# Shortening the normalization paths of both layers and the final norm: direct first h blocks, finer broadcast waits, three-part square sums, early output transposes

A Trainium2 kernel in raw Bass, reviewed for correctness before it was run.

## The reference

~~~python
import jax, jax.numpy as jnp
from jax import lax
import numpy as np
D_MODEL = 1024
BATCH = 1
SEQ = 1024
DEPTH = 2
LRU_WIDTH = D_MODEL
LRU_HEADS = 8
LRU_HEAD_DIM = LRU_WIDTH // LRU_HEADS
LRU_CONV = 4
LRU_C = 8.0
SC_WIDTH = D_MODEL
SC_HEADS = 8
SC_CONV = 3
POOL_WIDTH = 2 * D_MODEL
POOL_WINDOWS = (2, 4, 8, 16)
POOL_GROUPS = len(POOL_WINDOWS)
POOL_GROUP_DIM = POOL_WIDTH // POOL_GROUPS
EVEN_IN = 2 * LRU_WIDTH + 4 * SC_WIDTH
EVEN_SPLITS = (LRU_WIDTH, 2 * LRU_WIDTH, 2 * LRU_WIDTH + SC_WIDTH,
               2 * LRU_WIDTH + 2 * SC_WIDTH, 2 * LRU_WIDTH + 3 * SC_WIDTH)
N_EVEN = (DEPTH + 1) // 2
N_ODD = DEPTH // 2
EPS = 1e-6
kernel_name = "hybrid_rglru_shortconv_pool_adaln"
def rmsnorm(x, g):
    xf = x.astype(jnp.float32)
    y = xf * lax.rsqrt(jnp.mean(xf * xf, axis=-1, keepdims=True) + EPS)
    return (y * g.astype(jnp.float32)).astype(x.dtype)
def causal_dwconv(x, w, b=None):
    k_width = w.shape[0]
    s = x.shape[1]
    xp = jnp.pad(x, ((0, 0), (k_width - 1, 0), (0, 0)))
    y = xp[:, 0:s] * w[0]
    for k in range(1, k_width):
        y = y + xp[:, k:k + s] * w[k]
    if b is not None:
        y = y + b
    return y
def rg_lru(x, w_a, b_a, w_x, b_x, lam):
    bsz, s, width = x.shape
    xh = x.reshape(bsz, s, LRU_HEADS, LRU_HEAD_DIM)
    r = jax.nn.sigmoid(jnp.einsum('bshi,hij->bshj', xh, w_a).reshape(bsz, s, width) + b_a)
    i = jax.nn.sigmoid(jnp.einsum('bshi,hij->bshj', xh, w_x).reshape(bsz, s, width) + b_x)
    log_a = -LRU_C * r.astype(jnp.float32) * jax.nn.softplus(-lam.astype(jnp.float32))
    a = jnp.exp(log_a)
    mult = jnp.sqrt(-jnp.expm1(2.0 * log_a))
    reset = (jnp.arange(s) == 0)[None, :, None]
    mult = jnp.where(reset, jnp.ones_like(mult), mult)
    u = mult * (i.astype(jnp.float32) * x.astype(jnp.float32))
    def combine(left, right):
        a_l, b_l = left
        a_r, b_r = right
        return a_l * a_r, a_r * b_l + b_r
    _, h = lax.associative_scan(combine, (a, u), axis=1)
    return h.astype(x.dtype)
def causal_window_mean(x, window):
    s = x.shape[1]
    cs = jnp.cumsum(x.astype(jnp.float32), axis=1)
    lag = jnp.pad(cs, ((0, 0), (window, 0), (0, 0)))[:, :s]
    count = jnp.minimum(jnp.arange(1, s + 1), window).astype(jnp.float32)[None, :, None]
    return ((cs - lag) / count).astype(x.dtype)
def even_mixer(h, w_in, conv_w, conv_b, w_a, b_a, w_x, b_x, lam, sc_conv_w, w_out):
    proj = h @ w_in
    xa, ga, gb_post, gc_pre, v, gb = jnp.split(proj, EVEN_SPLITS, axis=-1)
    ya = rg_lru(causal_dwconv(xa, conv_w, conv_b), w_a, b_a, w_x, b_x, lam)
    yb = gb_post * causal_dwconv(gc_pre * v, sc_conv_w)
    y = jnp.concatenate([ya * jax.nn.silu(ga), yb * jax.nn.silu(gb)], axis=-1)
    return y @ w_out
def odd_mixer(h, w_in, w_grp, b_grp, scale, w_out):
    bsz, s, _ = h.shape
    proj = h @ w_in
    v, g = jnp.split(proj, 2, axis=-1)
    vg = v.reshape(bsz, s, POOL_GROUPS, POOL_GROUP_DIM)
    pooled = jnp.stack([causal_window_mean(vg[:, :, k], POOL_WINDOWS[k])
                        for k in range(POOL_GROUPS)], axis=2)
    mixed = jnp.einsum('bsgc,gcd->bsgd', pooled - vg, w_grp).reshape(bsz, s, POOL_WIDTH) + b_grp
    y = mixed * scale * jax.nn.silu(g)
    return y @ w_out
def setup_inputs(seed: int = 0) -> dict:
    key = jax.random.key(seed)
    ks = jax.random.split(key, 21)
    f32 = jnp.float32
    nrm = lambda k, shape, s: jax.random.normal(k, shape, f32) * s
    d = D_MODEL
    u = jax.random.uniform(ks[12], (N_EVEN, LRU_WIDTH), f32, minval=0.9, maxval=0.999)
    return {
        "x": nrm(ks[0], (BATCH, SEQ, d), 1.0),
        "c": nrm(ks[1], (BATCH, d), 1.0),
        "norm_g": 1.0 + nrm(ks[2], (DEPTH, d), 0.05),
        "mod_w": nrm(ks[3], (DEPTH, d, 3 * d), 0.5 * d ** -0.5),
        "mod_b": nrm(ks[4], (DEPTH, 3 * d), 0.02),
        "hy_w_in": nrm(ks[5], (N_EVEN, d, EVEN_IN), d ** -0.5),
        "hy_conv_w": nrm(ks[6], (N_EVEN, LRU_CONV, LRU_WIDTH), LRU_CONV ** -0.5),
        "hy_conv_b": nrm(ks[7], (N_EVEN, LRU_WIDTH), 0.02),
        "lru_w_a": nrm(ks[8], (N_EVEN, LRU_HEADS, LRU_HEAD_DIM, LRU_HEAD_DIM), LRU_HEAD_DIM ** -0.5),
        "lru_b_a": nrm(ks[9], (N_EVEN, LRU_WIDTH), 0.02),
        "lru_w_x": nrm(ks[10], (N_EVEN, LRU_HEADS, LRU_HEAD_DIM, LRU_HEAD_DIM), LRU_HEAD_DIM ** -0.5),
        "lru_b_x": nrm(ks[11], (N_EVEN, LRU_WIDTH), 0.02),
        "lru_lambda": jnp.log(u) - jnp.log1p(-u),
        "sc_conv_w": nrm(ks[13], (N_EVEN, SC_CONV, SC_WIDTH), SC_CONV ** -0.5),
        "hy_w_out": nrm(ks[14], (N_EVEN, LRU_WIDTH + SC_WIDTH, d), (LRU_WIDTH + SC_WIDTH) ** -0.5),
        "pool_w_in": nrm(ks[15], (N_ODD, d, 2 * POOL_WIDTH), d ** -0.5),
        "pool_w_grp": nrm(ks[16], (N_ODD, POOL_GROUPS, POOL_GROUP_DIM, POOL_GROUP_DIM), POOL_GROUP_DIM ** -0.5),
        "pool_b_grp": nrm(ks[17], (N_ODD, POOL_WIDTH), 0.02),
        "pool_scale": 1.0 + nrm(ks[18], (N_ODD, POOL_WIDTH), 0.1),
        "pool_w_out": nrm(ks[19], (N_ODD, POOL_WIDTH, d), POOL_WIDTH ** -0.5),
        "final_g": 1.0 + nrm(ks[20], (d,), 0.05),
    }
def reference(x, c, norm_g, mod_w, mod_b, hy_w_in, hy_conv_w, hy_conv_b, lru_w_a, lru_b_a,
              lru_w_x, lru_b_x, lru_lambda, sc_conv_w, hy_w_out, pool_w_in, pool_w_grp,
              pool_b_grp, pool_scale, pool_w_out, final_g):
    c_act = jax.nn.silu(c)
    for layer in range(DEPTH):
        mod = c_act @ mod_w[layer] + mod_b[layer]
        shift, scale, gate = jnp.split(mod, 3, axis=-1)
        h = rmsnorm(x, norm_g[layer]) * (1.0 + scale[:, None, :]) + shift[:, None, :]
        if layer % 2 == 0:
            e = layer // 2
            y = even_mixer(h, hy_w_in[e], hy_conv_w[e], hy_conv_b[e], lru_w_a[e], lru_b_a[e],
                           lru_w_x[e], lru_b_x[e], lru_lambda[e], sc_conv_w[e], hy_w_out[e])
        else:
            o = layer // 2
            y = odd_mixer(h, pool_w_in[o], pool_w_grp[o], pool_b_grp[o], pool_scale[o], pool_w_out[o])
        x = x + gate[:, None, :] * y
    return rmsnorm(x, final_g)
_drawn_inputs = setup_inputs
def setup_inputs(seed=0):
    import zlib
    import numpy as np
    out = dict(_drawn_inputs(seed))
    spreads = {}
    factors = {'hy_conv_b': 7.742,
     'lru_b_a': 64.0,
     'lru_b_x': 44.723,
     'pool_b_grp': 8.0,
     'pool_scale': 2.941}
    for name, (base, spread) in spreads.items():
        noise = np.random.default_rng([zlib.crc32(name.encode()), seed]).standard_normal(out[name].shape)
        drawn = base * np.exp(spread * noise) if base else spread * noise
        out[name] = __import__('jax').numpy.asarray(drawn.astype(out[name].dtype))
    for name, factor in factors.items():
        out[name] = (out[name] * factor).astype(out[name].dtype)
    return out
~~~

## The kernel before

This version passed the check below.

Parts that the change does not touch are left out, as marked.

~~~python
from contextlib import ExitStack
import concourse.bass as bass
from concourse import mybir
F32 = mybir.dt.float32
F32R = mybir.dt.float32r
ALU = mybir.AluOpType
ACT = mybir.ActivationFunctionType
P = 128
SLOTS = 4
RAW = 2
HALF = 512
EPS = 1e-6
LRU_C = 8.0
TINY = 2.0 ** -110
WINDOWS = (2, 4, 8, 16)
PAD = max(WINDOWS)
ROWS_A = (("norm_g", 16), ("mod_b", 48), ("conv_w", 32), ("conv_b", 8), ("b_a", 8), ("b_x", 8), ("lam", 8))
ROWS_B = (("sc_w", 24), ("pool_b", 16), ("pool_scale", 16), ("final_g", 8))
COL = {}
for _name, _n in ROWS_A + ROWS_B:
    COL[_name] = sum(COL[k][1] for k in COL), _n
COL = {k: v[0] for k, v in COL.items()}
NCOL = sum(n for _, n in ROWS_A + ROWS_B)
# ... lines 24 to 46 left out
def build(nc, x, c, norm_g, mod_w, mod_b, hy_w_in, hy_conv_w, hy_conv_b, lru_w_a, lru_b_a, lru_w_x, lru_b_x,
          lru_lambda, sc_conv_w, hy_w_out, pool_w_in, pool_w_grp, pool_b_grp, pool_scale, pool_w_out, final_g, out):
    S, D = x.shape[1:]
    KB = D // P
    SB = S // P
    NH = S // HALF
    HEADS = lru_w_a.shape[1]
    GROUPS = len(WINDOWS)
    GB = pool_w_grp.shape[2] // P
    NMOD = 3 * D
    assert S == D == 1024 and KB == HEADS == 8 and GB == 4 and lru_w_a.shape[2] == P
    J_C, J_XT = 0, 1
    J_VEC = J_XT + SB
# ... lines 60 to 70 left out
    J_OUT = J_STAT2 + 1
# ... lines 72 to 85 left out
    with ExitStack() as ctx:
        def sb(name, shape, dt=F32, stack=ctx):
            return stack.enter_context(nc.sbuf_tensor(name, shape, dt))
        def sem(name):
            return ctx.enter_context(nc.semaphore(name))
# ... lines 91 to 141 left out
        psum = ctx.enter_context(nc.psum_tensor("psum", [P, SLOTS, 1024], F32))
# ... lines 143 to 163 left out
        rstd_ready = sem("rstd_ready")
        xg_ready = sem("xg_ready")
        sq_ready = sem("sq_ready")
        ssq_added = sem("ssq_added")
        sd_ready = sem("sd_ready")
        diag0_ready = sem("diag0_ready")
        diag_ready = sem("diag_ready")
        xn_ready = sem("xn_ready")
        hx_ready = sem("hx_ready")
        hhi_ready = sem("hhi_ready")
        h_ready = sem("h_ready")
        modv_ready = sem("modv_ready")
        conv0 = sem("conv0")
        conv_tap = sem("conv_tap")
        xc_hi_ready = sem("xc_hi_ready")
        xc_ready = sem("xc_ready")
        sc0 = sem("sc0")
        sc_tap = sem("sc_tap")
        gx_done = sem("gx_done")
        th_ready = sem("th_ready")
# ... lines 184 to 209 left out
        def _(sp):
# ... lines 211 to 219 left out
            for b in range(SB):
                sp.dma_start(x_rows[:, b, :], x[0, b * P:(b + 1) * P, :]).then_inc(x_in[b], 16)
                if b:
                    parameter_rows(*params[b - 1])
            def stage_load(unit):
# ... lines 225 to 232 left out
                sp.dma_start(stage[:, unit % 4, :].rearrange("p (c n) -> p c n", c=2), src)\
                  .then_inc(stage_in[unit % 4], 16)
            def raw_load(at, src, blocks):
                sp.dma_start(raw[:, at, :].rearrange("p (k n) -> p k n", k=blocks), src).then_inc(raw_in[at], 16)
            hy_in = hy_w_in[0].rearrange("(k p) n -> p k n", p=P)
            pool_in = pool_w_in[0].rearrange("(k p) n -> p k n", p=P)
            def l0_loads(i, last, names=L0_UNITS):
                for name in names:
                    at, _, _, done = l0_unit(name, i)
# ... lines 242 to 275 left out
            l0_loads(HEADS - 1, True)
            def l1_loads(g, last):
                for name in L1_UNITS:
                    if last and name[-1] == "'":
# ... lines 280 to 290 left out
                    else:
                        raw_load(at, pool_w_out[0][bass.ds(g * (GB * P) + "ABCD".index(name[2]) * P, P), :]
                                 .rearrange("p (k n) -> p k n", k=1), 1)
            with sp.Fori(0, GROUPS - 1) as g:
                l1_loads(g, False)
            l1_loads(GROUPS - 1, True)
            for b in range(SB):
                j = Job(J_OUT + b)
                sp.wait_ge(evacuated[j.slot], j.read)
                sp.dma_start(out[0, b * P:(b + 1) * P, :], ob[:, b, :]).then_inc(out_done, 16)
            sp.wait_ge(out_done, 16 * SB)
        LAM_STEPS = 3
        CONSTS = 6
        @block.gpsimd
        def _(pool):
            nc.gpsimd.memset(ident[:, :], 0.0).then_inc(const_step, 1)
            nc.gpsimd.memset(ones[:, :], 1.0).then_inc(const_step, 1)
            nc.gpsimd.memset(cst[:, 0:1], EPS).then_inc(const_step, 1)
            nc.gpsimd.memset(cst[:, 1:2], TINY).then_inc(const_step, 1)
            nc.gpsimd.iota(pos[:, :], [[1, PAD]], base=1, channel_multiplier=0).then_inc(const_step, 1)
            pool.wait_ge(const_step, 5)
            nc.gpsimd.affine_select(out=ident[:, :], in_=ident[:, :], compare_op=ALU.not_equal, fill=1.0, base=0,
                                    pattern=[[-1, P]], channel_multiplier=1).then_inc(const_step, 1)
            nc.gpsimd.memset(mod_acc[:, 0:2 * D], 0.0).then_inc(stage_used, 1)
            pool.wait_ge(rstd_ready, 1)
            for b in range(SB):
                nc.gpsimd.tensor_scalar(diag0[:, b * P:(b + 1) * P], ident[:, :], rstd[:, 0, b:b + 1], None, ALU.mult)\
                  .then_inc(diag0_ready, 1)
            pool.wait_ge(evacuated[Job(J_BC0).slot], Job(J_BC0).read)
            for k in range(KB):
                nc.gpsimd.tensor_tensor(x_rows[:, k, :], xT[:, k, :], bc_sb, ALU.mult).then_inc(xn_ready, 1)
            pool.wait_ge(psum_full, Job(J_MOD0 + 1).full)
            nc.gpsimd.memset(mod_acc[:, :], 0.0).then_inc(mod_zero, 1)
        @block.scalar
        def _(act):
            def split_hi(dst, unit, n=1024, second=None):
                slot, landed, _, _ = unit
                act.wait_ge(raw_in[slot], landed)
                if second is not None:
                    act.wait_ge(gate_x_in, second)
                nc.scalar.activation(dst, raw[:, slot, 0:n], ACT.Copy).then_inc(hi_done, 1)
            def load_root():
                nc.scalar.activation(spare[:, :], cst[:, 0:1], ACT.Sqrt).then_inc(root_loaded, 1)
            def squares(k, turn, sq):
                if k >= 2:
                    act.wait_ge(ssq_added, (turn - 1) * (KB - 1) + k - 1)
                nc.scalar.activation(sq[k % 2], xT[:, k, :], ACT.Square).then_inc(sq_ready, 1)
            def root(turn, job):
                act.wait_ge(psum_full, job.full)
                nc.scalar.activation(sd[:, turn, :], psum[:, job.slot, 0:SB], ACT.Sqrt, scale=1.0 / D,
                                     bias=cst[:, 0:1]).then_inc(sd_ready, 1)
            def modulate(turn, hx):
                for k in range(KB):
                    if turn == 0 and k % (KB // 2) == 0:
                        act.wait_ge(modv_ready, 2 * k // KB + 1)
                    n = turn * KB + k
                    if turn and k == KB - 1:
                        act.wait_ge(evacuated[Job(J_BC1).slot], Job(J_BC1).read)
                    else:
                        act.wait_ge(xn_ready, n + 1)
                    nc.scalar.activation(hx[k % len(hx)], hx[k % len(hx)], ACT.Identity, scale=gsc[:, turn, k:k + 1],
                                         bias=modv[:, turn, k:k + 1]).then_inc(hx_ready, 1)
                    act.wait_ge(hx_ready, n + 1)
                    nc.scalar.activation(h_hi[:, k, :], hx[k % len(hx)], ACT.Copy).then_inc(hhi_ready, 1)
            act.wait_ge(evacuated[Job(J_C).slot], Job(J_C).read)
            nc.scalar.activation(ca[:, :], c_col[:, :], ACT.Sigmoid).then_inc(ca_sig, 1)
            act.wait_ge(const_step, CONSTS)
            load_root()
            for b in range(SB):
                act.wait_ge(x_in[b], 16)
                if b >= 2:
                    act.wait_ge(ss_ready, b - 1)
                nc.scalar.activation(y_hi[:, b % 2, :], x_rows[:, b, :], ACT.Square, accum_out=ss[:, b:b + 1])\
                  .then_inc(ss_ready, 1)
            act.wait_ge(ss_ready, SB)
            nc.scalar.activation(sd[:, 0, :], ss[:, :], ACT.Sqrt, scale=1.0 / D, bias=cst[:, 0:1]).then_inc(sd_ready, 1)
            split_hi(w_hi[:, 0, :], (0, 16, None, None))
            act.wait_ge(small, LAM_STEPS)
# ... lines 369 to 376 left out
            def l0(i, first):
# ... lines 378 to 386 left out
                nc.scalar.activation(XC, psum[:, job("xa").slot, :], ACT.Identity, scale=v("conv_w", 3 * HEADS + i),
                                     bias=v("conv_b", i)).then_inc(conv0, 1)
                split_hi(g_hi[:, :], l0_unit("G", i), 2 * P, 16 * (i + 1))
                act.wait_ge(evacuated[job("xa").slot], job("xa").read)
# ... lines 391 to 397 left out
                if not first:
                    act.wait_ge(y_ready, 2 * i)
                nc.scalar.activation(SC, Z, ACT.Copy, scale=v("sc_w", 2 * HEADS + i)).then_inc(sc0, 1)
                if first:
                    output_rows()
# ... lines 403 to 409 left out
                if first:
                    act.wait_ge(softplus_ready, 1)
                nc.scalar.activation(TH, R, ACT.Tanh, scale=c8[:, 0, bass.ds(i, 1)]).then_inc(th_ready, 1)
                nc.scalar.activation(A, R, ACT.Exp, scale=c8[:, 1, bass.ds(i, 1)]).then_inc(a_ready, 1)
                act.wait_ge(a_ready, i + 1)
                nc.scalar.activation(A2, A, ACT.Square).then_inc(a2_ready, 1)
                act.wait_ge(m2_done, i + 1)
                nc.scalar.activation(A2, TH, ACT.Sqrt, bias=cst[:, 1:2]).then_inc(m_ready, 1)
                if not first:
                    act.wait_ge(psum_full, job("O7").full)
# ... lines 420 to 442 left out
            modulate(1, [scr[:, 4 + n, :] for n in range(4)])
            def l1(g, first, last):
                def job(name):
                    return l1_job(name, g, first)
                def unit(name):
                    return l1_unit(name, g)
                def pair_y(n):
                    for m in range(2):
                        j = job(f"M{n + m}")
                        act.wait_ge(evacuated[j.slot], j.read)
                        nc.scalar.activation(y_hi[:, m, :], sg[:, m, :], ACT.Copy).then_inc(yhi_ready, 1)
                def gates(n):
                    j = job(f"G{n}")
                    act.wait_ge(ylo_ready, GB * g + (2 * HEADS + n - 1))
                    nc.scalar.activation(sg[:, n % 2, :], psum[:, j.slot, :], ACT.Sigmoid).then_inc(sg_ready, 1)
                for n in range(GB):
                    j = job(f"V{n}")
                    act.wait_ge(psum_full, j.full)
                    split_hi(w_hi[:, n % 2, :], unit(("V2", "V3", "G0", "G1")[n]))
                    if n or not first:
                        act.wait_ge(dlo_ready, GB * g + n)
                    nc.scalar.activation(vp[:, PAD:], psum[:, j.slot, :], ACT.Copy).then_inc(evacuated[j.slot], 1)
                    act.wait_ge(d_ready, GB * g + (n + 1))
                    nc.scalar.activation(d_hi[:, n, :], vp[:, PAD:], ACT.Copy).then_inc(dhi_ready, 1)
                if not first:
                    act.wait_ge(psum_full, job("Q7").full)
# ... lines 469 to 499 left out
            for k in range(KB):
# ... lines 501 to 503 left out
                squares(k, 2, (sg[:, 0, :], sg[:, 1, :]))
                nc.scalar.activation(xT[:, k, :], xT[:, k, :], ACT.Copy, scale=v("final_g", k)).then_inc(xg_ready, 1)
            root(2, Job(J_STAT2))
            act.wait_ge(evacuated[Job(J_STAT2).slot], Job(J_STAT2).read)
            for b in range(0, SB, 2):
                j = Job(J_OUT + b)
# ... lines 510 to 513 left out
        def _(dve):
            smalls = [0]
            def step(ins):
                smalls[0] += 1
                ins.then_inc(small, 1)
                dve.wait_ge(small, smalls[0])
            def split_lo(dst, hi, unit, n=1024):
                slot, _, done, _ = unit
                dve.wait_ge(hi_done, done)
                nc.vector.tensor_tensor(dst, raw[:, slot, 0:n], hi.bitcast(F32), ALU.subtract).then_inc(unit_done, 1)
            dve.wait_ge(psum_full, Job(J_C).full)
            nc.vector.tensor_copy(c_col[:, :], psum[:, J_C, 0:KB]).then_inc(evacuated[J_C], 1)
# ... lines 526 to 533 left out
            def add_unit(dst, src, k, signal):
                nc.vector.scalar_tensor_tensor(out=dst, in0=src, scalar=ca[:, bass.ds(k, 1)], in1=dst, op0=ALU.mult,
                                               op1=ALU.add).then_inc(signal, 1)
            def modulation(layer, blocks, job):
                lo, hi = blocks
                dve.wait_ge(psum_full, job.full)
                at = COL["mod_b"] + layer * 3 * KB
                nc.vector.tensor_tensor(modv[:, layer, lo:hi], psum[:, job.slot, 0:hi - lo],
                                        vec[:, at + lo:at + hi], ALU.add).then_inc(evacuated[job.slot], 1)
            def scale_norm(layer, job):
                dve.wait_ge(evacuated[job.slot], job.read)
                nc.vector.scalar_tensor_tensor(out=gsc[:, layer, :], in0=modv[:, layer, KB:2 * KB], scalar=1.0,
                                               in1=vec[:, COL["norm_g"] + layer * KB:COL["norm_g"] + (layer + 1) * KB],
                                               op0=ALU.add, op1=ALU.mult).then_inc(modv_ready, 1)
            def sum_squares(k, turn, sq, ssq):
                dve.wait_ge(sq_ready, (turn - 1) * KB + k + 1)
                if k == 0:
                    ins = nc.vector.tensor_copy(ssq, sq[0])
                else:
                    dve.wait_ge(ssq_added, (turn - 1) * (KB - 1) + k)
                    ins = nc.vector.tensor_tensor(ssq, ssq, sq[k % 2], ALU.add)
                ins.then_inc(ssq_added, 1)
            def inverse(turn, job):
                dve.wait_ge(sd_ready, turn + 1)
                done, value = (evacuated[job.slot], job.read) if job else (rstd_ready, 1)
                nc.vector.reciprocal(rstd[:, turn, :], sd[:, turn, :]).then_inc(done, 1)
                dve.wait_ge(done, value)
            def diagonals(turn, diag):
                for b in range(SB):
                    ins = nc.vector.tensor_scalar(diag[:, b * P:(b + 1) * P], ident[:, :], rstd[:, turn, b:b + 1], None,
                                                  ALU.mult)
                ins.then_inc(diag_ready, 1)
            def h_low(k, turn, hx):
                dve.wait_ge(hhi_ready, turn * KB + k + 1)
                nc.vector.tensor_tensor(h_lo[:, k, :], hx[k % len(hx)], h_hi[:, k, :].bitcast(F32), ALU.subtract)\
                  .then_inc(h_ready, 1)
            def normalize(turn, job, hx):
                dve.wait_ge(psum_full, job.full)
                for k in range(KB + 2):
                    if k < KB:
                        if k >= 4:
                            dve.wait_ge(h_ready, turn * KB + k - 3)
                        nc.vector.tensor_tensor(hx[k % 4], xT[:, k, :], psum[:, job.slot, :], ALU.mult)\
                          .then_inc(xn_ready if k < KB - 1 else evacuated[job.slot], 1)
                    if k >= 2:
                        h_low(k - 2, turn, hx)
            def softplus():
                e, ratio, square, series, result = (sps[:, n, :] for n in (1, 2, 3, 4, 5))
                terms = 9
                dve.wait_ge(lam_exp, 1)
                step(nc.vector.tensor_scalar(series, e, 2.0, None, ALU.add))
                step(nc.vector.reciprocal(ratio, series))
                step(nc.vector.tensor_tensor(ratio, ratio, e, ALU.mult))
                step(nc.vector.tensor_tensor(square, ratio, ratio, ALU.mult))
                step(nc.vector.tensor_scalar(series, square, 1.0 / (2 * terms + 1), None, ALU.mult))
                for n in range(terms - 1, 0, -1):
                    step(nc.vector.scalar_tensor_tensor(out=series, in0=series, scalar=1.0 / (2 * n + 1), in1=square,
# ... lines 591 to 596 left out
                step(nc.vector.tensor_scalar(c8[:, 0, :], result, LRU_C, None, ALU.mult))
                nc.vector.tensor_scalar(c8[:, 1, :], result, -LRU_C, None, ALU.mult).then_inc(softplus_ready, 1)
            def stage_add(unit):
                part, k = unit // KB, unit % KB
                dve.wait_ge(stage_in[unit % 4], 16 * (unit // 4 + 1))
                if unit == 2 * KB:
                    dve.wait_ge(xn_ready, KB)
                    nc.vector.tensor_scalar(gate_acc, stage[:, 0, :], ca[:, 0:1], None, ALU.mult).then_inc(stage_used, 1)
                    return
                dve.wait_ge(stage_used, stage_done(unit)[1] - 1)
# ... lines 607 to 628 left out
            step(nc.vector.tensor_tensor(sps[:, 0, :], sps[:, 0, :], v("lam", 0, HEADS), ALU.min))
            assert smalls[0] == LAM_STEPS
            for k in range(4, KB):
                stage_add(k)
                if k == 5:
                    split_lo(w_lo[:, 0, :], w_hi[:, 0, :], (0, None, 1, None))
            split_lo(w_lo[:, 1, :], w_hi[:, 1, :], (1, None, 2, None))
            modulation_half(0)
            stage_add(KB + 2)
            for k in range(KB // 2):
                h_low(k, 0, hx0)
                if k < KB // 2 - 1:
                    for unit in range(KB + 3 + 2 * k, min(KB + 5 + 2 * k, 2 * KB)):
                        stage_add(unit)
            softplus()
            modulation_half(1)
            for k in range(KB // 2, KB):
                h_low(k, 0, hx0)
                stage_add(2 * KB + k - KB // 2)
            def residual(k, layer, job):
                dve.wait_ge(psum_full, job.full)
                nc.vector.scalar_tensor_tensor(out=xT[:, k, :], in0=psum[:, job.slot, :],
                                               scalar=modv[:, layer, 2 * KB + k:2 * KB + k + 1], in1=xT[:, k, :],
                                               op0=ALU.mult, op1=ALU.add).then_inc(evacuated[job.slot], 1)
            def add_mod(i, chunk):
                slot, landed, _, done = l0_unit(f"M{chunk}", i)
# ... lines 655 to 657 left out
            def l0(i, first):
                def job(name):
                    return l0_job(name, i, first)
                def outs(*blocks):
                    if not first:
                        for k in blocks:
# ... lines 664 to 670 left out
                for n, back in enumerate((1, 2, 3)):
                    if n:
                        dve.wait_ge(conv_tap, 2 * i + n)
                    nc.vector.scalar_tensor_tensor(out=XC[:, back:], in0=psum[:, xa.slot, 0:S - back],
                                                   scalar=v("conv_w", (3 - back) * HEADS + i), in1=XC[:, back:],
                                                   op0=ALU.mult, op1=ALU.add)\
                      .then_inc(conv_tap if n < 2 else evacuated[xa.slot], 1)
                split_lo(g_lo[:, :], g_hi[:, :], l0_unit("G", i), 2 * P)
                outs(0, 1)
# ... lines 680 to 682 left out
                dve.wait_ge(xc_hi_ready, i + 1)
                nc.vector.tensor_tensor(xc_lo[:, :], XC, xc_hi[:, :].bitcast(F32), ALU.subtract).then_inc(xc_ready, 1)
                split_lo(w_lo[:, 1, :], w_hi[:, 1, :], l0_unit("ga", i))
                if first:
# ... lines 687 to 699 left out
                for n, back in enumerate((1, 2)):
                    if n:
                        dve.wait_ge(sc_tap, 2 * i + 1)
                    nc.vector.scalar_tensor_tensor(out=SC[:, back:], in0=Z[:, 0:S - back],
                                                   scalar=v("sc_w", (2 - back) * HEADS + i), in1=SC[:, back:],
                                                   op0=ALU.mult, op1=ALU.add).then_inc(sc_tap, 1)
                outs(5)
                if first:
# ... lines 708 to 723 left out
                dve.wait_ge(u_done, i + 1)
                nc.vector.tensor_tensor_scan(R, A, G, 0.0, ALU.mult, ALU.add).then_inc(scan_done, 1)
                if not first:
                    output_rows()
# ... lines 728 to 751 left out
                nc.vector.tensor_tensor(y_lo[:, 1, :], SGB, y_hi[:, 1, :].bitcast(F32), ALU.subtract)\
                  .then_inc(ylo_ready, 1)
            l0(0, True)
            with dve.Fori(1, HEADS) as i:
                l0(i, False)
            modulation(1, (0, 3 * KB), Job(J_MOD1))
            scale_norm(1, Job(J_MOD1))
            sq, ssq = (scr[:, 0, :], scr[:, 1, :]), scr[:, 2, :]
            for k in range(KB):
                residual(k, 0, Job(J_L0O + k))
                if k:
                    sum_squares(k - 1, 1, sq, ssq)
            inverse(1, Job(J_STAT1))
            diagonals(1, scr[:, 3, :])
            normalize(1, Job(J_BC1), [scr[:, 4 + n, :] for n in range(4)])
            step(nc.vector.tensor_copy(fix[:, :], pos[:, :]))
            for n in range(GROUPS):
                step(nc.vector.tensor_scalar(icnt[:, n, :], fix[:, :], float(WINDOWS[n]), None, ALU.min))
                step(nc.vector.reciprocal(icnt[:, n, :], icnt[:, n, :]))
            for buf in (vp, *win):
                nc.vector.memset(buf[:, 0:PAD], 0.0).then_inc(pads, 1)
            dve.wait_ge(pads, 3)
            sums = [0]
            def l1(g):
# ... lines 776 to 778 left out
                def unit(name):
                    return l1_unit(name, g)
                def window_step(ins):
                    sums[0] += 1
                    ins.then_inc(win_step, 1)
                    dve.wait_ge(win_step, sums[0])
                def queued(*blocks):
                    if not first:
                        for k in blocks:
                            residual(k, 1, job(f"Q{k}"))
                def outs(*blocks):
                    for k in blocks:
                        residual(k, 1, job(f"O{k}"))
# ... lines 792 to 815 left out
                def mixed(n):
# ... lines 817 to 819 left out
                    nc.vector.scalar_tensor_tensor(out=sg[:, n % 2, :], in0=psum[:, j.slot, :],
                                                   scalar=v("pool_b", GB * g + n), in1=sg[:, n % 2, :],
                                                   op0=ALU.add, op1=ALU.mult).then_inc(evacuated[j.slot], 1)
                def mixed_lo(n):
                    dve.wait_ge(yhi_ready, 2 * HEADS + GB * g + n + 1)
                    nc.vector.tensor_tensor(y_lo[:, n % 2, :], sg[:, n % 2, :], y_hi[:, n % 2, :].bitcast(F32),
                                            ALU.subtract).then_inc(ylo_ready, 1)
                for n in range(GB):
                    split_lo(w_lo[:, n % 2, :], w_hi[:, n % 2, :], unit(("V2", "V3", "G0", "G1")[n]))
# ... lines 829 to 853 left out
                if g < GROUPS - 1:
                    split_lo(w_lo[:, 1, :], w_hi[:, 1, :], unit("V1'"))
                mixed_lo(2)
                mixed_lo(3)
            for g in range(GROUPS):
                l1(g)
            sq, ssq = (sg[:, 0, :], sg[:, 1, :]), vp[:, PAD:]
            for k in range(KB):
                residual(k, 1, Job(J_L1O + k))
                if k:
                    sum_squares(k - 1, 2, sq, ssq)
            inverse(2, Job(J_STAT2))
            for b in range(1, SB, 2):
                j = Job(J_OUT + b)
                dve.wait_ge(psum_full, j.full)
                nc.vector.tensor_scalar(ob[:, b, :], psum[:, j.slot, :], rstd[:, 2, b:b + 1], None, ALU.mult)\
                  .then_inc(evacuated[j.slot], 1)
        @block.tensor
        def _(pe):
            def take(job):
                if job.const >= SLOTS or not isinstance(job.turn, int):
                    pe.wait_ge(evacuated[job.slot], job.free)
            def products(dst, whi, wlo, xhi, xlo, first, last):
                for hh in range(NH):
                    cols = slice(hh * HALF, (hh + 1) * HALF)
# ... lines 879 to 883 left out
                return ins
            def product(job, blocks):
                take(job)
                for n, block in enumerate(blocks):
                    ins = products(psum[:, job.slot, :], *block, n == 0, n == len(blocks) - 1)
                ins.then_inc(psum_full, 1)
            def weights(slot):
                return [(w_hi[:, slot, k * P:(k + 1) * P], w_lo[:, slot, k * P:(k + 1) * P], h_hi[:, k, :],
# ... lines 892 to 894 left out
            def first_projects(jobs, turn, half, second_unit):
# ... lines 896 to 901 left out
                for k, n in order:
                    pe.wait_ge(h_ready, turn * KB + k + 1)
                    if (k, n) == (0, 1):
                        pe.wait_ge(unit_done, second_unit)
                    ins = products(psum[:, jobs[n].slot, :], *weights(n)[k], k == 0, k == KB - 1)
                    if k == KB - 1:
                        ins.then_inc(psum_full, 1)
            def out_project(job, k):
                product(job, [(wo_hi[:, m, k * P:(k + 1) * P], wo_lo[:, m, k * P:(k + 1) * P], y_hi[:, m, :],
                               y_lo[:, m, :]) for m in range(2)])
            def column_sums(job, acc, blocks):
                take(job)
                for n in range(blocks):
                    ins = nc.tensor.matmul(psum[:, job.slot, n:n + 1], acc[:, n * P:(n + 1) * P], ones[:, 0:1],
                                           start=True, stop=True)
                ins.then_inc(psum_full, 1)
            def square_sums(job, turn, ssq, last):
                take(job)
                pe.wait_ge(ssq_added, turn * (KB - 1))
                for n, part in enumerate((ssq, last)):
                    if n:
                        pe.wait_ge(sq_ready, turn * KB)
                    for b in range(SB):
                        ins = nc.tensor.matmul(psum[:, job.slot, b:b + 1], part[:, b * P:(b + 1) * P], ones[:, 0:1],
                                               start=n == 0 and b == 0, stop=n == 1, skip_group_check=True)
                ins.then_inc(psum_full, 1)
            def broadcast(job, diag, ready, value):
                take(job)
                pe.wait_ge(ready, value)
                for hh in range(NH):
                    cols = slice(hh * HALF, (hh + 1) * HALF)
                    ins = nc.tensor.matmul(psum[:, job.slot, cols], ones[:, :], diag[:, cols], start=True, stop=True)
                ins.then_inc(psum_full, 1)
            pe.wait_ge(const_step, CONSTS)
            pe.wait_ge(c_in, 16)
            nc.tensor.transpose(psum[:, J_C, 0:KB], rows_c[:, :], ident[0:KB, 0:KB]).then_inc(psum_full, 1)
            for b in range(SB):
                j = Job(J_XT + b)
                take(j)
                pe.wait_ge(x_in[b], 16)
                for k in range(KB):
                    ins = nc.tensor.transpose(psum[:, j.slot, k * P:(k + 1) * P], x_rows[:, b, k * P:(k + 1) * P],
                                              ident[:, :])
                ins.then_inc(psum_full, 1)
            j = Job(J_VEC)
            take(j)
            pe.wait_ge(rows_in, 16 * (len(ROWS_A) + len(ROWS_B)))
            nc.tensor.transpose(psum[:, j.slot, 0:P], rows_a[:, :], ident[:, :])
            nc.tensor.transpose(psum[:, j.slot, P:NCOL], rows_b[:, :], ident[0:NCOL - P, 0:NCOL - P])\
              .then_inc(psum_full, 1)
            broadcast(Job(J_BC0), diag0, diag0_ready, SB)
            for half in range(2):
                pe.wait_ge(*stage_done((half + 1) * KB - 1))
                if half == 0:
                    column_sums(Job(J_MOD0), mod_acc[:, 0:D], KB)
                else:
                    for n in range(KB):
                        ins = nc.tensor.matmul(psum[:, Job(J_MOD0 + 1).slot, n:n + 1],
                                               mod_acc[:, D + n * P:D + (n + 1) * P], ones[:, 0:1], start=False,
                                               stop=True, skip_group_check=True)
                    ins.then_inc(psum_full, 1)
                if half == 0:
                    take(Job(J_MOD0 + 1))
                    for k in range(2):
                        pe.wait_ge(stage_in[k], 16 * (KB // 4 + 1))
                        for n in range(KB):
                            ins = nc.tensor.matmul(psum[:, Job(J_MOD0 + 1).slot, n:n + 1],
                                                   stage[:, k, n * P:(n + 1) * P], ca[:, k:k + 1],
                                                   start=k == 0 and n == 0, stop=False, skip_group_check=True)
                        ins.then_inc(stage_summed, 1)
                    pe.wait_ge(unit_done, 1)
                first_projects((Job(J_L0), Job(J_L0 + 1)), 0, half, 2)
            def l0(i, first):
                for name in (L0_FIRST if first else L0_NEXT):
# ... lines 976 to 991 left out
                    else:
# ... lines 993 to 999 left out
                        project(j, slot)
            l0(0, True)
            with pe.Fori(1, HEADS) as i:
                l0(i, False)
            pe.wait_ge(unit_done, l0_unit("M2", HEADS - 1)[3])
            column_sums(Job(J_MOD1), mod_acc, 3 * KB)
            pe.wait_ge(ylo_ready, 2 * HEADS)
            pe.wait_ge(unit_done, l0_unit("WoB", HEADS - 1)[3])
            for k in range(KB):
                out_project(Job(J_L0O + k), k)
            square_sums(Job(J_STAT1), 1, scr[:, 2, :], scr[:, (KB - 1) % 2, :])
            broadcast(Job(J_BC1), scr[:, 3, :], diag_ready, 1)
            def l1(g, first):
                for name in (L1_FIRST if first else L1_NEXT):
                    j = l1_job(name, g, first)
                    n = int(name[1])
                    if name[0] in "QO":
                        if n == 0 and name[0] == "Q":
                            pe.wait_ge(ylo_ready, GB * g + 2 * HEADS)
                            pe.wait_ge(unit_done, l1_unit("WoD", g - 1)[3])
                        elif n == 0:
                            pe.wait_ge(ylo_ready, GB * g + (2 * HEADS + 2))
                            pe.wait_ge(unit_done, l1_unit("WoB", g)[3])
                        out_project(j, n)
                    elif name[0] == "M":
                        if n == 0:
                            pe.wait_ge(dlo_ready, GB * g + GB)
                        pe.wait_ge(unit_done, l1_unit("M01" if n < 2 else "M23", g)[3])
                        slot, cols = n // 2, (n % 2) * P
                        product(j, [(w_hi[:, slot, k * 2 * P + cols:k * 2 * P + cols + P],
                                     w_lo[:, slot, k * 2 * P + cols:k * 2 * P + cols + P], d_hi[:, k, :], d_lo[:, k, :])
                                    for k in range(GB)])
                    else:
# ... lines 1033 to 1043 left out
                            pe.wait_ge(unit_done, l1_unit(name + "'", g - 1)[3])
                        project(j, slot)
            l1(0, True)
            with pe.Fori(1, GROUPS) as g:
                l1(g, False)
            pe.wait_ge(ylo_ready, 2 * HEADS + GB * GROUPS)
            pe.wait_ge(unit_done, l1_unit("WoD", GROUPS - 1)[3])
            for k in range(KB):
                out_project(Job(J_L1O + k), k)
            square_sums(Job(J_STAT2), 2, vp[:, PAD:], sg[:, (KB - 1) % 2, :])
            pe.wait_ge(xg_ready, KB)
            for b in range(SB):
                j = Job(J_OUT + b)
                take(j)
                for k in range(KB):
                    ins = nc.tensor.transpose(psum[:, j.slot, k * P:(k + 1) * P], xT[:, k, b * P:(b + 1) * P],
                                              ident[:, :])
                ins.then_inc(psum_full, 1)
_INS = ["x", "c", "norm_g", "mod_w", "mod_b", "hy_w_in", "hy_conv_w", "hy_conv_b", "lru_w_a", "lru_b_a", "lru_w_x",
        "lru_b_x", "lru_lambda", "sc_conv_w", "hy_w_out", "pool_w_in", "pool_w_grp", "pool_b_grp", "pool_scale",
        "pool_w_out", "final_g"]
def kernel(**inputs):
    import numpy as np
    import concourse.bacc as bacc
    from concourse.bass_utils import run_bass_kernel_spmd
    nc = bacc.Bacc("TRN2", target_bir_lowering=False, num_devices=1, dynamic_dma_scratch_size=512)
    arrays, args = {}, []
    for name in _INS:
        a = np.ascontiguousarray(inputs[name])
        arrays[f"in_{name}"] = a
        args.append(nc.dram_tensor(f"in_{name}", a.shape, mybir.dt.from_np(a.dtype), kind="ExternalInput").ap())
    out = nc.dram_tensor("out", arrays["in_x"].shape, F32, kind="ExternalOutput").ap()
# ... lines 1076 to 1079 left out
~~~

## The change

The change trims the serial chain around each normalization. For the first h block of each phase, ScalarE writes the rounded `h_hi` straight from the normalized rows, while VectorE computes the same affine into a spare buffer and subtracts, so one ScalarE round trip disappears. The last two squared blocks go to TensorE as separate summands. The diagonal broadcast starts once half the diagonal is ready, and the final output transposes of blocks 0 to 5 are slipped between the square sums.

~~~diff
--- before.py
+++ after.py
@@ -170,8 +170,9 @@
         diag_ready = sem("diag_ready")
         xn_ready = sem("xn_ready")
         hx_ready = sem("hx_ready")
         hhi_ready = sem("hhi_ready")
+        h_first = sem("h_first")
         h_ready = sem("h_ready")
         modv_ready = sem("modv_ready")
         conv0 = sem("conv0")
         conv_tap = sem("conv_tap")
@@ -298,8 +299,9 @@
                 j = Job(J_OUT + b)
                 sp.wait_ge(evacuated[j.slot], j.read)
                 sp.dma_start(out[0, b * P:(b + 1) * P, :], ob[:, b, :]).then_inc(out_done, 16)
             sp.wait_ge(out_done, 16 * SB)
+        FIRST_H = {(0, 0): diag0, (0, KB // 2): x_rows[:, 0, :], (1, 0): scr[:, 8, :]}
         LAM_STEPS = 3
         CONSTS = 6
         @block.gpsimd
         def _(pool):
@@ -328,13 +330,14 @@
                 act.wait_ge(raw_in[slot], landed)
                 if second is not None:
                     act.wait_ge(gate_x_in, second)
                 nc.scalar.activation(dst, raw[:, slot, 0:n], ACT.Copy).then_inc(hi_done, 1)
+            hx_count = [0]
             def load_root():
                 nc.scalar.activation(spare[:, :], cst[:, 0:1], ACT.Sqrt).then_inc(root_loaded, 1)
             def squares(k, turn, sq):
                 if k >= 2:
-                    act.wait_ge(ssq_added, (turn - 1) * (KB - 1) + k - 1)
+                    act.wait_ge(ssq_added, (turn - 1) * (KB - 2) + k - 1)
                 nc.scalar.activation(sq[k % 2], xT[:, k, :], ACT.Square).then_inc(sq_ready, 1)
             def root(turn, job):
                 act.wait_ge(psum_full, job.full)
                 nc.scalar.activation(sd[:, turn, :], psum[:, job.slot, 0:SB], ACT.Sqrt, scale=1.0 / D,
@@ -347,11 +350,16 @@
                     if turn and k == KB - 1:
                         act.wait_ge(evacuated[Job(J_BC1).slot], Job(J_BC1).read)
                     else:
                         act.wait_ge(xn_ready, n + 1)
+                    if (turn, k) in FIRST_H:
+                        nc.scalar.activation(h_hi[:, k, :], hx[k % len(hx)], ACT.Identity, scale=gsc[:, turn, k:k + 1],
+                                             bias=modv[:, turn, k:k + 1]).then_inc(hhi_ready, 1)
+                        continue
+                    hx_count[0] += 1
                     nc.scalar.activation(hx[k % len(hx)], hx[k % len(hx)], ACT.Identity, scale=gsc[:, turn, k:k + 1],
                                          bias=modv[:, turn, k:k + 1]).then_inc(hx_ready, 1)
-                    act.wait_ge(hx_ready, n + 1)
+                    act.wait_ge(hx_ready, hx_count[0])
                     nc.scalar.activation(h_hi[:, k, :], hx[k % len(hx)], ACT.Copy).then_inc(hhi_ready, 1)
             act.wait_ge(evacuated[Job(J_C).slot], Job(J_C).read)
             nc.scalar.activation(ca[:, :], c_col[:, :], ACT.Sigmoid).then_inc(ca_sig, 1)
             act.wait_ge(const_step, CONSTS)
@@ -549,9 +557,9 @@
                 dve.wait_ge(sq_ready, (turn - 1) * KB + k + 1)
                 if k == 0:
                     ins = nc.vector.tensor_copy(ssq, sq[0])
                 else:
-                    dve.wait_ge(ssq_added, (turn - 1) * (KB - 1) + k)
+                    dve.wait_ge(ssq_added, (turn - 1) * (KB - 2) + k)
                     ins = nc.vector.tensor_tensor(ssq, ssq, sq[k % 2], ALU.add)
                 ins.then_inc(ssq_added, 1)
             def inverse(turn, job):
                 dve.wait_ge(sd_ready, turn + 1)
@@ -559,12 +567,20 @@
                 nc.vector.reciprocal(rstd[:, turn, :], sd[:, turn, :]).then_inc(done, 1)
                 dve.wait_ge(done, value)
             def diagonals(turn, diag):
                 for b in range(SB):
-                    ins = nc.vector.tensor_scalar(diag[:, b * P:(b + 1) * P], ident[:, :], rstd[:, turn, b:b + 1], None,
-                                                  ALU.mult)
-                ins.then_inc(diag_ready, 1)
+                    nc.vector.tensor_scalar(diag[:, b * P:(b + 1) * P], ident[:, :], rstd[:, turn, b:b + 1], None,
+                                            ALU.mult).then_inc(diag_ready, 1)
             def h_low(k, turn, hx):
+                if (turn, k) in FIRST_H:
+                    place = FIRST_H[turn, k]
+                    nc.vector.tensor_scalar(place, hx[k % len(hx)], gsc[:, turn, k:k + 1],
+                                            modv[:, turn, k:k + 1], ALU.mult, ALU.add).then_inc(h_first, 1)
+                    dve.wait_ge(h_first, list(FIRST_H).index((turn, k)) + 1)
+                    dve.wait_ge(hhi_ready, turn * KB + k + 1)
+                    nc.vector.tensor_tensor(h_lo[:, k, :], place, h_hi[:, k, :].bitcast(F32), ALU.subtract)\
+                      .then_inc(h_ready, 1)
+                    return
                 dve.wait_ge(hhi_ready, turn * KB + k + 1)
                 nc.vector.tensor_tensor(h_lo[:, k, :], hx[k % len(hx)], h_hi[:, k, :].bitcast(F32), ALU.subtract)\
                   .then_inc(h_ready, 1)
             def normalize(turn, job, hx):
@@ -574,9 +590,12 @@
                         if k >= 4:
                             dve.wait_ge(h_ready, turn * KB + k - 3)
                         nc.vector.tensor_tensor(hx[k % 4], xT[:, k, :], psum[:, job.slot, :], ALU.mult)\
                           .then_inc(xn_ready if k < KB - 1 else evacuated[job.slot], 1)
-                    if k >= 2:
+                    if k == 0:
+                        dve.wait_ge(xn_ready, turn * KB + 1)
+                        h_low(0, turn, hx)
+                    elif k >= 3:
                         h_low(k - 2, turn, hx)
             def softplus():
                 e, ratio, square, series, result = (sps[:, n, :] for n in (1, 2, 3, 4, 5))
                 terms = 9
@@ -634,15 +653,17 @@
                     split_lo(w_lo[:, 0, :], w_hi[:, 0, :], (0, None, 1, None))
             split_lo(w_lo[:, 1, :], w_hi[:, 1, :], (1, None, 2, None))
             modulation_half(0)
             stage_add(KB + 2)
+            dve.wait_ge(xn_ready, 1)
             for k in range(KB // 2):
                 h_low(k, 0, hx0)
                 if k < KB // 2 - 1:
                     for unit in range(KB + 3 + 2 * k, min(KB + 5 + 2 * k, 2 * KB)):
                         stage_add(unit)
             softplus()
             modulation_half(1)
+            dve.wait_ge(xn_ready, KB // 2 + 1)
             for k in range(KB // 2, KB):
                 h_low(k, 0, hx0)
                 stage_add(2 * KB + k - KB // 2)
             def residual(k, layer, job):
@@ -758,9 +779,9 @@
             scale_norm(1, Job(J_MOD1))
             sq, ssq = (scr[:, 0, :], scr[:, 1, :]), scr[:, 2, :]
             for k in range(KB):
                 residual(k, 0, Job(J_L0O + k))
-                if k:
+                if 0 < k < KB - 1:
                     sum_squares(k - 1, 1, sq, ssq)
             inverse(1, Job(J_STAT1))
             diagonals(1, scr[:, 3, :])
             normalize(1, Job(J_BC1), [scr[:, 4 + n, :] for n in range(4)])
@@ -859,9 +880,9 @@
                 l1(g)
             sq, ssq = (sg[:, 0, :], sg[:, 1, :]), vp[:, PAD:]
             for k in range(KB):
                 residual(k, 1, Job(J_L1O + k))
-                if k:
+                if 0 < k < KB - 1:
                     sum_squares(k - 1, 2, sq, ssq)
             inverse(2, Job(J_STAT2))
             for b in range(1, SB, 2):
                 j = Job(J_OUT + b)
@@ -914,22 +935,23 @@
                 for n in range(blocks):
                     ins = nc.tensor.matmul(psum[:, job.slot, n:n + 1], acc[:, n * P:(n + 1) * P], ones[:, 0:1],
                                            start=True, stop=True)
                 ins.then_inc(psum_full, 1)
-            def square_sums(job, turn, ssq, last):
+            def square_sums(job, turn, n, part):
+                if n == 0:
+                    take(job)
+                    pe.wait_ge(ssq_added, turn * (KB - 2))
+                else:
+                    pe.wait_ge(sq_ready, turn * KB - 2 + n)
+                for b in range(SB):
+                    ins = nc.tensor.matmul(psum[:, job.slot, b:b + 1], part[:, b * P:(b + 1) * P], ones[:, 0:1],
+                                           start=n == 0 and b == 0, stop=n == 2, skip_group_check=True)
+                if n == 2:
+                    ins.then_inc(psum_full, 1)
+            def broadcast(job, diag, ready):
                 take(job)
-                pe.wait_ge(ssq_added, turn * (KB - 1))
-                for n, part in enumerate((ssq, last)):
-                    if n:
-                        pe.wait_ge(sq_ready, turn * KB)
-                    for b in range(SB):
-                        ins = nc.tensor.matmul(psum[:, job.slot, b:b + 1], part[:, b * P:(b + 1) * P], ones[:, 0:1],
-                                               start=n == 0 and b == 0, stop=n == 1, skip_group_check=True)
-                ins.then_inc(psum_full, 1)
-            def broadcast(job, diag, ready, value):
-                take(job)
-                pe.wait_ge(ready, value)
                 for hh in range(NH):
+                    pe.wait_ge(ready, (hh + 1) * SB // NH)
                     cols = slice(hh * HALF, (hh + 1) * HALF)
                     ins = nc.tensor.matmul(psum[:, job.slot, cols], ones[:, :], diag[:, cols], start=True, stop=True)
                 ins.then_inc(psum_full, 1)
             pe.wait_ge(const_step, CONSTS)
@@ -948,9 +970,9 @@
             pe.wait_ge(rows_in, 16 * (len(ROWS_A) + len(ROWS_B)))
             nc.tensor.transpose(psum[:, j.slot, 0:P], rows_a[:, :], ident[:, :])
             nc.tensor.transpose(psum[:, j.slot, P:NCOL], rows_b[:, :], ident[0:NCOL - P, 0:NCOL - P])\
               .then_inc(psum_full, 1)
-            broadcast(Job(J_BC0), diag0, diag0_ready, SB)
+            broadcast(Job(J_BC0), diag0, diag0_ready)
             for half in range(2):
                 pe.wait_ge(*stage_done((half + 1) * KB - 1))
                 if half == 0:
                     column_sums(Job(J_MOD0), mod_acc[:, 0:D], KB)
@@ -1006,10 +1028,11 @@
             pe.wait_ge(ylo_ready, 2 * HEADS)
             pe.wait_ge(unit_done, l0_unit("WoB", HEADS - 1)[3])
             for k in range(KB):
                 out_project(Job(J_L0O + k), k)
-            square_sums(Job(J_STAT1), 1, scr[:, 2, :], scr[:, (KB - 1) % 2, :])
-            broadcast(Job(J_BC1), scr[:, 3, :], diag_ready, 1)
+            for n, part in enumerate((scr[:, 2, :], scr[:, 0, :], scr[:, 1, :])):
+                square_sums(Job(J_STAT1), 1, n, part)
+            broadcast(Job(J_BC1), scr[:, 3, :], diag_ready)
             def l1(g, first):
                 for name in (L1_FIRST if first else L1_NEXT):
                     j = l1_job(name, g, first)
                     n = int(name[1])
@@ -1049,17 +1072,29 @@
             pe.wait_ge(ylo_ready, 2 * HEADS + GB * GROUPS)
             pe.wait_ge(unit_done, l1_unit("WoD", GROUPS - 1)[3])
             for k in range(KB):
                 out_project(Job(J_L1O + k), k)
-            square_sums(Job(J_STAT2), 2, vp[:, PAD:], sg[:, (KB - 1) % 2, :])
-            pe.wait_ge(xg_ready, KB)
-            for b in range(SB):
+            def to_rows(b, blocks):
                 j = Job(J_OUT + b)
-                take(j)
-                for k in range(KB):
+                if 0 in blocks:
+                    take(j)
+                for k in blocks:
                     ins = nc.tensor.transpose(psum[:, j.slot, k * P:(k + 1) * P], xT[:, k, b * P:(b + 1) * P],
                                               ident[:, :])
-                ins.then_inc(psum_full, 1)
+                if KB - 1 in blocks:
+                    ins.then_inc(psum_full, 1)
+            early, late = range(KB - 2), range(KB - 2, KB)
+            square_sums(Job(J_STAT2), 2, 0, vp[:, PAD:])
+            pe.wait_ge(xg_ready, KB - 2)
+            to_rows(0, early)
+            square_sums(Job(J_STAT2), 2, 1, sg[:, 0, :])
+            to_rows(1, early)
+            square_sums(Job(J_STAT2), 2, 2, sg[:, 1, :])
+            pe.wait_ge(xg_ready, KB)
+            to_rows(0, late)
+            to_rows(1, late)
+            for b in range(2, SB):
+                to_rows(b, range(KB))
 _INS = ["x", "c", "norm_g", "mod_w", "mod_b", "hy_w_in", "hy_conv_w", "hy_conv_b", "lru_w_a", "lru_b_a", "lru_w_x",
         "lru_b_x", "lru_lambda", "sc_conv_w", "hy_w_out", "pool_w_in", "pool_w_grp", "pool_b_grp", "pool_scale",
         "pool_w_out", "final_g"]
 def kernel(**inputs):
~~~

## The check

The check is the build for the chip, then a run in the instruction-level simulator with its race detector on. The run must end, and the outputs must be finite and agree with the reference within bounds. The ways it can end:

A. it passes
B. a data race: two accesses to the same memory (SBUF, PSUM or DRAM) that nothing orders, a PSUM bank conflict among them
C. a semaphore race: a wait that different increments can meet, or an increment or clear that is not ordered with a wait and can change what the wait sees
D. deadlock or hang: instructions wait on each other for ever, whether the build finds the cycle, the simulator stops, or the run times out
E. NaN or inf turns up in an output or on the way
F. wrong values: finite, but they differ from the reference by more than the check allows
G. a read of memory that was never written or still holds another tile's data, or an access out of bounds
H. the build refuses the kernel: no space, an operand or instruction that the hardware rules do not allow, or a check of the builder such as low-precision accumulation
I. the chip stops the program with an error

## The review, before the run

**Square sums.** VectorE now calls `sum_squares` for blocks 0..5, which gives 6 = KB-2 increments of `ssq_added` per turn.
- `squares` at k=7 waits for (turn-1)*6+6, which is the add that read `sq[1]`. At k=6 it waits for 5 in turn 1, the add that read `sq[0]`.
- Blocks 6 and 7 therefore remain in `sq[0]` and `sq[1]`. TensorE reads exactly those after `sq_ready` reaches turn*8-1 and turn*8.
- The partial sum waits for 6 and then 12. Only the first matmul has `start`, so the zero region is cleared once and later parts accumulate. Safe.

**Final transposes.** STAT2, OUT+0 and OUT+1 are consecutive jobs in different slots, so the open sums share no bank with the early transposes.
- `psum_full` still rises in job order: STAT2 at n=2, then OUT+0 and OUT+1 in their `late` calls.
- Blocks 0..5 are covered by `xg_ready` ≥ 6 and blocks 6 and 7 by 8. ScalarE scales each `xT` block in place separately. No wait cycle found.

**Broadcast.** Both diagonals now produce 8 increments. The waits at 4 and 8 match columns 0..511 and 512..1023.

**Counters.** `hx_ready` rises 6 times in turn 0 and 7 times in turn 1, and `hx_count` follows that. `h_first` takes 1, 2, 3 in dictionary order.

**normalize, turn 1.** `h_low` runs for 0 at k=0 and for 1..7 at k=3..9, once each. The overwrite of `hx[k % 4]` waits for `h_ready` k-3, and that `h_low` has always been issued. VectorE waits for `xn_ready` ≥ 9, its own increment, before reading `hx[0]`.

**Scratch places.** `diag0` was last read by the BC0 broadcast, which precedes `xn_ready` 1 through the evacuation. `x_rows[:, 0, :]` is free by h_low(4), because `hhi_ready` 1 and `h_first` 1 were already waited for. `scr[:, 8, :]` needs at least nine slots, and `diag0` must be usable as an operand unsliced. Neither declaration is shown, so a small doubt remains.

**Numerics.** `h_hi + h_lo` equals the VectorE value, whatever small rounding difference ScalarE's fused affine makes.

**Least trusted place: the scalar operands of the new VectorE instruction.** `h_low` now reads `gsc[:, turn, k:k + 1]` and `modv[:, turn, k:k + 1]` on VectorE. Previously only ScalarE read `gsc`, behind `act.wait_ge(modv_ready, ...)`. VectorE itself writes `gsc`.

- Turn 1: the `gsc` write comes long before. VectorE later waits on its own `ssq_added`, `evacuated` and `xn_ready`, so it is covered.
- Turn 0, k=0: after `modulation_half(0)` come `stage_add(KB + 2)`, whose `stage_used` wait concerns an earlier stage add, and `dve.wait_ge(xn_ready, 1)`. That semaphore is raised by GpSimd, which never waits for `modv_ready`. The later `hhi_ready` wait would order the write through ScalarE, but it stands after the `tensor_scalar`.
- Turn 0, k=4: `modulation_half(1)` is followed only by `dve.wait_ge(xn_ready, KB // 2 + 1)`, again GpSimd's. Then the `tensor_scalar` reads gsc columns that the preceding VectorE work just wrote.

Nothing visible makes VectorE wait for `modv_ready`. Program order on VectorE is not enough. The Trainium skill's VectorE page reports exactly this pattern, a [P,1] result used as the next op's scalar without a semaphore, as read stale in every trial. The kernel elsewhere respects the rule: `inverse` ends with `dve.wait_ge(done, value)` before `diagonals` uses `rstd` as a scalar.

The body of `modulation_half` is not shown. Its sibling `scale_norm` ends at `.then_inc(modv_ready, 1)` with no wait, and the old code gave no reason for one. `modv` itself is probably covered by the `evacuated` wait before `gsc` is computed. A race detector should report an unordered write and read of `gsc`. Only a hidden wait or explicit drain before the read would close this.

Chances: A 26%, B 62%, C 2%, D 2%, E 1%, F 2%, G 2%, H 3%, I 0%.

Forecast: B

## The result

The version failed with a data race.

~~~text
RaceCondition: Single-core race (core 0)
READ(gsc) without proper synchronization with prior op WRITE(gsc) which is DVE instruction #26, but this READ is only synchronized with DVE instructions through #25.
Prior Instruction I-1205 : DVE TensorScalarPtr wait:S[evacuated3]>=3 out=[dt.float32@gsc_set:[[16, 128], [1, 4]]] in=[dt.float32@modv_set+8:[[48, 128], [1, 4]], 1, dt.float32@vec_set:[[192, 128], [1, 4]]] op0=AluOpType.add reverse0=False op1=AluOpType.mult reverse1=False apply_transpose=False is_tensor_scalar_addr=False is_scalar_tensor_tensor=True is_tensor_tensor_scan=False negate_second_output=False  update:S[modv_ready]++1
Current Instruction I-1210 : DVE TensorScalarPtr wait:S[xn_ready]>=1 out=[dt.float32@mod_acc_set+2048:[[3072, 128], [1, 1024]]] in=[dt.float32@st0_set:[[13312, 128], [1, 1024]], dt.float32@gsc_set:[[16, 128], [1, 1]], dt.float32@modv_set:[[48, 128], [1, 1]]] op0=AluOpType.mult reverse0=False op1=AluOpType.add reverse1=False apply_transpose=False is_tensor_scalar_addr=False is_scalar_tensor_tensor=False is_tensor_tensor_scan=False negate_second_output=False  update:S[h_first]++1
~~~

## The repair

A later version passed the same check. Against the failing version:

~~~diff
--- before.py
+++ after.py
@@ -566,22 +566,23 @@
                 done, value = (evacuated[job.slot], job.read) if job else (rstd_ready, 1)
                 nc.vector.reciprocal(rstd[:, turn, :], sd[:, turn, :]).then_inc(done, 1)
                 dve.wait_ge(done, value)
             def diagonals(turn, diag):
                 for b in range(SB):
                     nc.vector.tensor_scalar(diag[:, b * P:(b + 1) * P], ident[:, :], rstd[:, turn, b:b + 1], None,
                                             ALU.mult).then_inc(diag_ready, 1)
             def h_low(k, turn, hx):
                 if (turn, k) in FIRST_H:
-                    place = FIRST_H[turn, k]
+                    place, at = FIRST_H[turn, k], list(FIRST_H).index((turn, k)) + 1
+                    dve.wait_ge(modv_ready, at)
                     nc.vector.tensor_scalar(place, hx[k % len(hx)], gsc[:, turn, k:k + 1],
                                             modv[:, turn, k:k + 1], ALU.mult, ALU.add).then_inc(h_first, 1)
-                    dve.wait_ge(h_first, list(FIRST_H).index((turn, k)) + 1)
+                    dve.wait_ge(h_first, at)
                     dve.wait_ge(hhi_ready, turn * KB + k + 1)
                     nc.vector.tensor_tensor(h_lo[:, k, :], place, h_hi[:, k, :].bitcast(F32), ALU.subtract)\
                       .then_inc(h_ready, 1)
                     return
                 dve.wait_ge(hhi_ready, turn * KB + k + 1)
                 nc.vector.tensor_tensor(h_lo[:, k, :], hx[k % len(hx)], h_hi[:, k, :].bitcast(F32), ALU.subtract)\
                   .then_inc(h_ready, 1)
             def normalize(turn, job, hx):
                 dve.wait_ge(psum_full, job.full)
~~~

## Why

**What changed.** Before this change `h_low` on VectorE read only `hx` and `h_hi`. In the lines shown, `gsc` was read only by ScalarE in `modulate`. In turn 0 that read stood behind `act.wait_ge(modv_ready, 2 * k // KB + 1)`. The new branch makes VectorE a second reader: `nc.vector.tensor_scalar(place, hx[k % len(hx)], gsc[:, turn, k:k + 1], ...)`. VectorE is also the writer of `gsc`. The branch has no wait for that write ahead of the read.

**Matching the message to the code.**
- The current instruction, I-1210, waits for `S[xn_ready]>=1` and updates `S[h_first]`. It reads column 0 of both `gsc_set` and `modv_set`. This is `h_low(0, 0, hx0)`, the call behind `dve.wait_ge(xn_ready, 1)`. Its output at `mod_acc_set+2048` is `diag0`, the place for key `(0, 0)`.
- The prior instruction, I-1205, writes four columns of `gsc_set` and updates `S[modv_ready]`. It belongs to the first half of the modulation, which the code calls as `modulation_half(0)`.

**Order of events.**
1. VectorE issues the `gsc` write, and its completion raises `modv_ready`.
2. `stage_add(KB + 2)` follows in the code.
3. `dve.wait_ge(xn_ready, 1)` follows. GpSimd raises this semaphore in its `x_rows` loop. The visible waits before that loop are `const_step`, `rstd_ready` and `evacuated[Job(J_BC0).slot]`. None of them depends on `modv_ready`.
4. The `tensor_scalar` reads `gsc`.

No wait between 1 and 4 implies that the write has completed. The checker counts exactly that: the write is DVE instruction #26, and the read is ordered only through #25. `modv` is not reported. I-1205 itself waits for `S[evacuated3]>=3`, and in the visible sibling functions that is the semaphore the `modv` add increments. That probably makes #25 the `modv` add.

The wait that would have ordered the write, `dve.wait_ge(hhi_ready, turn * KB + k + 1)`, reaches it through ScalarE's `modv_ready` wait. It stands after the `tensor_scalar`.

**The repair.** The line that removes the fault is `dve.wait_ge(modv_ready, at)`, placed before the `tensor_scalar`. `at` is 1, 2 or 3 in the order of `FIRST_H`. The values 1 and 2 are those ScalarE already waits for at k = 0 and k = 4. The third increment comes from `scale_norm(1, Job(J_MOD1))`. The increment rides on the producing instruction, so this is a cure, not a way of quieting the check. The wait cannot hang, because its producers stand earlier in VectorE's own program. Replacing `list(FIRST_H).index((turn, k)) + 1` by `at` in the `h_first` wait keeps the same value and has nothing to do with the fault.

**What the evidence does not settle.** The run stopped at key `(0, 0)`. Key `(0, KB // 2)` has the same shape: `modulation_half(1)`, then `dve.wait_ge(xn_ready, KB // 2 + 1)`, which is again GpSimd's semaphore. It would very likely have been reported next (not run). At `(1, 0)`, VectorE waits on its own later increments before the read, so the third wait is probably redundant (not run). Moving the `hhi_ready` wait above the `tensor_scalar` should also order the turn-0 reads, at the cost of running after ScalarE (not run).

## On a chip

The hazard is real in kind: the Trainium skill's VectorE page measured a [P,1] scalar read stale when the next VectorE op used it with no semaphore between. The same page says that one intervening VectorE op removes the effect, and `stage_add(KB + 2)` stands between the two at the reported place, so harm there is not shown. At k = 4 no VectorE op is visible between `modulation_half(1)` and the read, so stale scale values are more plausible there (not run).

## The review in hindsight

The forecast and the named place were both right. The deciding step was asking what each wait between the write and the new read implies: "That semaphore is raised by GpSimd, which never waits for `modv_ready`." The review then noticed that the `hhi_ready` wait "stands after the `tensor_scalar`", and it separated `modv`, covered by the `evacuated` wait, from `gsc`. The message agrees with each of these points.

One flaw is real. For both turn-0 places the review said the skill "reports exactly this pattern, a [P,1] result used as the next op's scalar". At k = 0 the read is not the next VectorE op, because the review itself lists `stage_add(KB + 2)` in between, and the same page says one intervening op removes the measured staleness. The comparison fits k = 4 better. The race report does not depend on it, since the checker gave no credit to program order on VectorE.

## What to carry to other kernels

When work moves from one engine to another, list every operand of the moved instruction, the small [P,1] scalars included, and find the wait that orders each on the new engine. A wait that protected the old reader does not by itself protect the new one, even when the new reader is the engine that wrote the value. For each wait already in front of the read, ask which engine raises it and whether that engine itself waited for the producer. A wait placed after the read does not order the write before it.
